# A change to a kernel

A Trainium2 kernel in Tile for eight cores. Each change is traced through the code before it is run; then its result is given, and at the end why.

## The inputs

From the reference program:

~~~python
D_MODEL = 1024
BATCH = 1
SEQ = 512
DEPTH = 2
GRID_W = 64
CTX_LEN = 256
N_MIXERS = 2
N_RWKV = (DEPTH + 1) // 2
N_GLA = DEPTH // 2
NORM_EPS = 1e-6
RWKV_HEAD = 64
RWKV_HEADS = D_MODEL // RWKV_HEAD
DECAY_LORA = 64
ICLR_LORA = 64
GATE_LORA = 128
RWKV_GN_EPS = 64e-5
GLA_HEADS = 4
GLA_QK = D_MODEL // 2
GLA_DK = GLA_QK // GLA_HEADS
GLA_DV = D_MODEL // GLA_HEADS
GLA_GATE_RANK = 16
GLA_GATE_NORM = 16.0
GLA_CHUNK = 64
GLA_CONV_CH = 2 * GLA_QK + D_MODEL
GLA_IN = GLA_CONV_CH + D_MODEL + 2 * GLA_GATE_RANK
CONV_K = 3
PEER_HEADS = 8
N_KEYS = 128
N_EXPERTS = N_KEYS * N_KEYS
PEER_QDIM = 256
PEER_TOPK = 16
PEER_BLOCK = 128
kernel_name = "hybrid_rwkv7_gla_peer_dit"
~~~

The reference program's inputs, by name, type and shape, before any split over the cores:

~~~text
x: bfloat16 [1, 512, 1024]
c: bfloat16 [1, 1024]
ctx: bfloat16 [1, 256, 1024]
c_ctx: bfloat16 [1024]
ada_w: bfloat16 [2, 1024, 6144]
ada_b: bfloat16 [2, 6144]
norm_mix: bfloat16 [2, 1024]
norm_ffn: bfloat16 [2, 1024]
rw_mix: bfloat16 [1, 6, 1024]
rw_w_rkv: bfloat16 [1, 3, 1024, 1024]
rw_w0: bfloat16 [1, 2, 1024]
rw_w1: bfloat16 [1, 2, 1024, 64]
rw_w2: bfloat16 [1, 2, 64, 1024]
rw_a0: bfloat16 [1, 2, 1024]
rw_a1: bfloat16 [1, 2, 1024, 64]
rw_a2: bfloat16 [1, 2, 64, 1024]
rw_g1: bfloat16 [1, 1024, 128]
rw_g2: bfloat16 [1, 128, 1024]
rw_k_k: bfloat16 [1, 1024]
rw_k_a: bfloat16 [1, 1024]
rw_r_k: bfloat16 [1, 16, 64]
rw_ln_w: bfloat16 [1, 1024]
rw_ln_b: bfloat16 [1, 1024]
rw_w_o: bfloat16 [1, 1024, 1024]
gla_w_in: bfloat16 [1, 1024, 3104]
gla_conv: bfloat16 [1, 3, 3, 1, 2048]
gla_gk_up: bfloat16 [1, 2, 16, 512]
gla_gk_b: bfloat16 [1, 2, 512]
gla_head_norm: bfloat16 [1, 256]
gla_w_o: bfloat16 [1, 1024, 1024]
peer_wq: bfloat16 [2, 1024, 2048]
peer_keys: bfloat16 [2, 8, 2, 128, 128]
peer_u: bfloat16 [2, 16384, 1024]
peer_v: bfloat16 [2, 16384, 1024]
final_norm: bfloat16 [1024]
~~~

## The kernel

This version passes the check below. Parts that the changes do not touch are left out, as marked.

~~~python
import concourse.bass as bass
import concourse.tile as tile
from concourse import mybir
F = mybir.dt
ACT = mybir.ActivationFunctionType
ALU = mybir.AluOpType
AX = mybir.AxisListType
GRP = [list(range(8))]
ALL8 = ("core_a", "core_b", "hbm")
KB = 1024
def input_shard_spec():
    return {
# ... lines 13 to 32 left out
class K:
    def __init__(self, tc, ins, outs, big, per, psp):
        self.tc, self.nc, self.ins, self.outs = tc, tc.nc, ins, outs
        self.big, self.per, self.psp = big, per, psp
        self.n = 0
        self.cc = 0
    def b(self, name, shape, dt, off):
        self.n += 1
        return self.big.tile(shape, dt, name=f"{name}_{self.n}", offset=int(off * KB))
    def p(self, name, shape, dt):
        self.n += 1
        return self.per.tile(shape, dt, name=f"{name}_{self.n}")
    def hold(self, off, kb, dep, eng):
        t = self.b("hold", [128, int(kb * 256)], F.float32, off)
        (eng.copy if eng is self.nc.scalar else eng.tensor_copy)(t[0:1, 0:1], dep)
    def ps(self, shape, dt=F.float32):
        self.n += 1
        return self.psp.tile(shape, dt, name=f"ps_{self.n}", tag="ps")
    def dump(self, name, ap, shape, dt):
        if DBG:
            d = self.nc.dram_tensor(name, shape, dt)
            self.nc.sync.dma_start(d.ap() if hasattr(d, "ap") and callable(d.ap) else d[tuple(slice(None) for _ in shape)], ap)
    def gather(self, dst, src, pat):
        tc = self.tc
        with tc.collective(replica_groups=GRP, shared_outs=[dst], sems=1) as cc:
            inc = cc.remote_dma_broadcast_einops(dst, src, remote_sem=cc.sems[0], repeat=pat)
            cc.wait_inc(cc.sems[0], inc, acquire=[dst])
    def a2a(self, dst, src, pat):
        tc = self.tc
        with tc.collective(replica_groups=GRP, shared_outs=[dst], sems=1) as cc:
            inc = cc.remote_dma_broadcast_einops(dst, src, remote_sem=cc.sems[0], rearrange=pat)
            cc.wait_inc(cc.sems[0], inc, acquire=[dst])
    def rsqrt(self, y, x, t, iters=2):
# ... lines 66 to 68 left out
        for _ in range(iters):
# ... lines 70 to 72 left out
    def rstd_cols(self, x, n, off, sc):
        nc = self.nc
        ps = self.ps([128, n])
        for w in range(2):
            sq = self.b("sq", [128, 4, n], F.bfloat16, off + w * n / 128)
# ... lines 78 to 86 left out
    def consts(self):
# ... lines 88 to 90 left out
        g.affine_select(idf[:], idf[:], [[-1, 128]], ALU.not_equal, 1.0, base=0, channel_multiplier=1)
        self.idh = self.p("idh", [128, 128], F.float16)
        v.tensor_copy(self.idh[:], idf[:])
        self.idb = self.p("idb", [128, 128], F.bfloat16)
# ... lines 95 to 97 left out
        self.ones_b = self.p("ones_b", [128, 128], F.bfloat16)
        v.memset(self.ones_b[:], 1.0)
        self.fi = self.p("fi", [128, 128], F.int32)
        g.iota(self.fi[:], [[1, 128]], base=0, channel_multiplier=0)
# ... lines 102 to 113 left out
    def vectors(self):
        nc, I = self.nc, self.ins
        e = nc.sync
        rows = lambda ap: ap.rearrange("(k p) -> k p", p=128)
        self.Wa = self.b("vrows_a", [32, 128], F.bfloat16, 172)
        e.dma_start(self.Wa[0:8, :], rows(I["c"][0]))
        e.dma_start(self.Wa[8:16, :], rows(I["c_ctx"][:]))
# ... lines 121 to 131 stand in the diff
        for r, nm in ((0, "rw_k_k"), (1, "rw_k_a"), (3, "rw_ln_w"), (4, "rw_ln_b")):
            e.dma_start(M[r:r + 1, :], I[nm][:, :])
        e.dma_start(M[2:3, :], I["rw_r_k"][:, :, :].rearrange("a h k -> a (h k)"))
        e.dma_start(M[5:7, :], I["rw_w0"][0])
        e.dma_start(M[7:9, :], I["rw_a0"][0])
    def turn_rows(self, dst, src, n):
        pt = self.ps([128, 128], F.bfloat16)
        self.nc.tensor.transpose(pt[:, 0:n], src[:], self.idb[0:n, 0:n])
        self.nc.vector.tensor_copy(dst, pt[:, 0:n])
    def vectors2(self):
        nc = self.nc
        self.vt = self.p("vt", [128, 104], F.float32)
        self.mt = self.p("mt", [128, 21], F.float32)
        self.turn_rows(self.vt[:, 0:32], self.Wa, 32)
        th = self.p("th", [128, 16], F.float32)
        nc.scalar.activation(th[:], self.vt[:, 0:16], ACT.Tanh, scale=0.5)
        nc.vector.tensor_scalar(th[:], th[:], 0.5, 0.5, ALU.mult, ALU.add)
        self.sc = self.p("sc", [128, 8, 2], F.float16)
        nc.vector.tensor_tensor(self.sc[:].rearrange("p k s -> p s k"), th[:].rearrange("p (s k) -> p s k", s=2),
                                self.vt[:, 0:16].rearrange("p (s k) -> p s k", s=2), ALU.mult)
        self.turn_rows(self.mt[:, 9:21], self.Ma, 12)
# ... lines 153 to 159 stand in the diff
        aw = self.b("adaw", [128, 8, 768], F.bfloat16, off)
        for h in range(4):
            self.nc.sync.dma_start(aw[:, 2 * h:2 * h + 2], self.ins["ada_w"][l, 256 * h:256 * h + 256].rearrange("(k p) e -> p k e", p=128))
        return aw
    def ada_mul(self, l, aw):
        nc = self.nc
        ps = self.ps([128, 12])
# ... lines 167 to 169 left out
        mine = self.mine if l == 0 else self.p("modm", [128, 6, 2], F.float32)
        mine = mine[:, 0:12].rearrange("p (j s) -> p j s", s=2) if l == 0 else mine[:]
        nc.vector.tensor_tensor(mine, ps[:].rearrange("p (j s) -> p j s", s=2),
                                self.mt[:, 9 + 6 * l:15 + 6 * l].unsqueeze(2).to_broadcast([128, 6, 2]), ALU.add)
        mod = self.p("mod", [128, 8, 12], F.float32)
        if l == 0:
            both = self.b("modlora", [128, 8, 204], F.float32, 57)
            self.gather(both[:], self.mine[:], "R p f -> S p R f")
            self.lora1 = both[:, :, 12:204].bitcast(F.bfloat16)
            nc.vector.tensor_copy(mod[:], both[:, :, 0:12])
        else:
            self.gather(mod[:], mine.rearrange("p j s -> p (j s)"), "R p f -> S p R f")
        self.mod[l] = mod[:].rearrange("p r (j s) -> p (r j) s", s=2)
    def modAB(self, l, kind, gcol):
# ... lines 184 to 186 left out
        nc.vector.scalar_tensor_tensor(A[:], m[:, 8 * kind + 8:8 * kind + 16, :], 1.0,
                                       self.vt[:, gcol:gcol + 8].unsqueeze(2).to_broadcast([128, 8, 2]), ALU.add, ALU.mult)
        return A, m[:, 8 * kind:8 * kind + 8, :]
    def load_x(self):
        nc, I = self.nc, self.ins
        pid = nc.sync.partition_id()
        xr = self.xr = self.b("xrows", [100, 1024], F.bfloat16, 168)
        x, c = I["x"][0], I["ctx"][0]
# ... lines 195 to 202 left out
    def stage_in(self):
        nc, v = self.nc, self.nc.vector
        ps = self.ps([128, 8, 128], F.bfloat16)
# ... lines 206 to 209 left out
    def stage_in2(self):
# ... lines 211 to 213 left out
        nc.scalar.copy(xT[:, :, 0:64], xP[:, :, 1:65])
        nc.scalar.copy(xT[:, :, 64:96], xP[:, :, 67:99])
        xn = self.b("xn", [128, 8, 100], F.float32, 42)
        v.tensor_tensor(xn[:], xP[:], rs[:].unsqueeze(1).to_broadcast([128, 8, 100]), ALU.mult)
        self.xn = xn
    def w_rkv(self, j, wts, hs=(0, 1)):
        ws = wts.setdefault(j, [])
        for h in hs:
            w = self.b(f"wrkv{j}{h}", [128, 4, 1024], F.bfloat16, 64 + 16 * j + 8 * h)
            self.nc.sync.dma_start(w[:], self.ins["rw_w_rkv"][0, j, 512 * h:512 * h + 512].rearrange("(k p) e -> p k e", p=128))
            ws.append(w)
    def project0(self, wts):
# ... lines 226 to 229 left out
        for s, (lo, hi) in enumerate(((0, 66), (66, 100))):
            n = hi - lo
            e = nc.gpsimd if s else v
            e.tensor_tensor(hP[:, :, lo:hi], xn[:, :, lo:hi], A[:, :, s:s + 1].to_broadcast([128, 8, n]), ALU.mult)
            e.tensor_tensor(hP[:, :, lo:hi], hP[:, :, lo:hi], B[:, :, s:s + 1].to_broadcast([128, 8, n]), ALU.add)
# ... lines 235 to 239 left out
        for (o, n, c0) in ((0, 64, 1), (64, 32, 67)):
            nc.scalar.copy(hc[:, :, o:o + n], hP[:, :, c0:c0 + n])
# ... lines 242 to 244 left out
        for j in (1, 4, 5, 2, 0, 3):
            t = self.b(f"xj{j}", [128, 8, 96], F.float16, 151 + 1.5 * j if j else 36)
            e = nc.gpsimd if j == 3 else v
            e.tensor_tensor(t[:], xh[:], self.mur[:, 8 * j:8 * j + 8, :], ALU.mult)
            e.tensor_tensor(t[:], t[:], hc[:], ALU.add)
            xj[j] = t
        hid = self.b("hid", [128, 3, 96], F.float16, 112)
        lw = self.lora1
        ps = self.ps([128, 3, 96])
        for q, j in enumerate((1, 4, 5)):
            for k in range(8):
                nc.tensor.matmul(ps[:, q, :], lhsT=lw[:, k, q * 128:q * 128 + 128], rhs=xj[j][:, k, :], start=k == 0, stop=k == 7)
        nc.scalar.activation(hid[:, 0, :], ps[:, 0, :], ACT.Tanh)
        nc.scalar.copy(hid[:, 1, :], ps[:, 1, :])
# ... lines 259 to 267 stand in the diff
        def proj(q, j):
            for half in range(2):
                ps = self.ps([128, 4, 96])
                for s in range(4):
                    S = 4 * half + s
                    for k in range(8):
                        nc.tensor.matmul(ps[:, s, :], lhsT=wts[q][k // 4][:, k % 4, S * 128:S * 128 + 128], rhs=xj[j][:, k, :], start=k == 0, stop=k == 7)
# ... lines 275 to 285 stand in the diff
        g.iota(pi[:], [[0, 128]], base=0, channel_multiplier=1)
        self.mk, self.mg = [], []
        xo = self.xo = self.b("xo", [128, 128], F.int32, 182.5)
        v.tensor_tensor(xo[:], pi[:], self.fi[:], ALU.bitwise_xor)
        for d in range(2):
# ... lines 291 to 295 left out
            self.mk.append(m)
        for d in range(2):
            m = self.p(f"mg{d}", [128, 128], F.uint16)
            v.scalar_tensor_tensor(m[:], xo[:], 64.0, self.mk[d][:, 1, :], ALU.is_lt, ALU.mult)
            self.mg.append(m)
    def levels(self):
        nc, v, g = self.nc, self.nc.vector, self.nc.gpsimd
        th = self.b("lvth", [128, 8, 128], F.float16, 12)
        for j in range(8):
            v.tensor_scalar(th[:, j, :], self.xo[:], float(1 << j), None, ALU.is_ge)
        df = self.b("lvdf", [128, 7, 128], F.float16, 14)
        v.tensor_tensor(df[:], th[:, 1:8, :], th[:, 0:7, :], ALU.subtract)
        self.lvl = []
        for d in range(2):
            lv = self.b(f"lvl{d}", [128, 7, 128], F.float16, 16 + 1.75 * d)
            m = self.b(f"lvm{d}", [128, 128], F.float16, 183 + 0.25 * d)
            v.tensor_copy(m[:], self.mk[1 - d][:, 0, :])
            bc = lambda t: t[:].unsqueeze(1).to_broadcast([128, 7, 128])
            v.tensor_tensor(lv[:], df[:], bc(m), ALU.mult)
            v.tensor_tensor(lv[:], lv[:], bc(self.idh), ALU.add)
            self.lvl.append(lv)
    def rwkv_consts(self):
        nc, v, g = self.nc, self.nc.vector, self.nc.gpsimd
        self.rst = self.b("rst", [128, 768], F.float32, 21.5)
        g.memset(self.rst[:], 1.0)
        g.memset(self.rst[:].rearrange("p (a b) -> p a b", a=6)[:, :, 0:1], 0.0)
# ... lines 322 to 328 stand in the diff
        self.bdr = self.p("hselr", [128, 2], F.float32r)
        v.tensor_copy(self.bdr[:], self.bd[:])
        bt = self.p("bdx", [128, 6, 12], F.float32)
        g.memset(bt[:], 0.0)
        for i in range(6):
            g.tensor_copy(bt[:, i, 2 * i:2 * i + 2], self.bd[:])
        self.E = self.b("E", [12, 6, 128], F.float32r, 24.5)
        for q in range(2):
            ps = self.ps([128, 4, 128])
# ... lines 338 to 350 stand in the diff
        o = dst.rearrange("p (q e t) -> p e q t", e=2, t=128)
        t = t[:].rearrange("p (q e) t -> p e q t", e=2)
        sg = 1 if d == 0 else -1
        for e, op in enumerate((ALU.is_gt, ALU.is_ge)):
            self.nc.gpsimd.affine_select(o[:, e], t[:, e], [[0, 2], [sg, 128]], op, 0.0, base=0, channel_multiplier=-sg)
        self.nc.gpsimd.affine_select(o[:, 0, 1], o[:, 0, 1], [[-1, 128]], ALU.not_equal, 1.0, base=0, channel_multiplier=1)
    def rwkv_zero2(self):
        self.ABD = self.b("ABD", [128, 12, 128], F.float16, 157)
# ... lines 359 to 380 stand in the diff
            aa = self.b(f"aa{d}", [128, 768], F.float32, B_[1])
            for dst, q, wt, col in ((th, 0, self.w2, d), (aa, 1, self.a2, 2 + d)):
                for part, n0 in ((0, 0), (1, 256)):
                    n = 256 if part == 0 else 512
# ... lines 385 to 390 stand in the diff
            if d == 0:
                v.tensor_tensor_scan(c[:], self.rst[:], lw[:], 0.0, ALU.mult, ALU.add)
            else:
                v.tensor_tensor_scan(c[:, ::-1], self.rst[:], lw[:, ::-1], 0.0, ALU.mult, ALU.add)
            c3 = r3(c)
            ref = self.p("ref", [128, 6], F.float32)
            v.tensor_scalar(ref[:], c3[:, :, 127 if d == 0 else 0], 0.5, None, ALU.mult)
            v.tensor_tensor(c3, c3, ref[:].unsqueeze(2).to_broadcast([128, 6, 128]), ALU.subtract)
            E3 = self.b(f"E3{d}", [128, 768], F.float32, B_[4])
# ... lines 400 to 404 left out
            E1 = self.b(f"E1{d}", [128, 768], F.float32, B_[5])
            E2 = self.b(f"E2{d}", [128, 768], F.float32, B_[6])
# ... lines 407 to 410 left out
            g.tensor_tensor(dg[:], bc(self.idf[:], 6), es[:].unsqueeze(2).to_broadcast([128, 6, 128]), ALU.mult)
            a = self.b(f"a{d}", [128, 768], F.float32, B_[0])
            g.tensor_scalar(a[:], aa[:], 0.5, 0.5, ALU.mult, ALU.add)
            kd = self.b(f"kd{d}", [128, 768], F.float32, B_[3])
            v.tensor_scalar(kd[:], aa[:], kah[:], ka1[:], ALU.mult, ALU.add)
            g.tensor_tensor(a[:], a[:], E2[:], ALU.mult)
            KD.append(kd)
            for L, t in ((AA, a), (C, c), (E1s, E1), (E2s, E2), (E3s, E3), (ES, es), (EC, ec), (DG, dg)):
                L.append(t)
    def rwkv(self):
        nc, v, g, s = self.nc, self.nc.vector, self.nc.gpsimd, self.nc.scalar
        KKc, KAc, RKc = (self.mt[:, q:q + 1] for q in range(3))
        rkv = self.rkv[:].rearrange("p r (q t) -> p r q t", q=3)
        hid = self.hida[:].rearrange("p r (q t) -> p r q t", q=3)
        r3 = lambda t: t[:].rearrange("p (a b) -> p a b", a=6)
        bc = lambda ap, n: ap.unsqueeze(1).to_broadcast([128, n, 128])
# ... lines 427 to 430 left out
        base, (AA, C, E1s, E2s, E3s, ES, EC, DG, KD) = self.base, self.dec
        R, Kt, V = (self.b(nm, [128, 768], F.float16, 166 + 1.5 * q) for q, nm in enumerate("rkv"))
        for dst, src in zip(both(V), seq(rkv, 2)):
            s.copy(dst, src)
        QK, KI, BI = [], [], []
        for d in range(2):
            QK.append(self.b(f"QK{d}", [128, 6, 2, 128], F.float32r, (64, 101)[d]))
            KI.append(self.b(f"KI{d}", [128, 6, 128], F.float32r, (70, 107)[d]))
            BI.append(self.b(f"BI{d}", [128, 6, 128], F.float32r, (73, 76)[d]))
# ... lines 440 to 443 left out
        with self.tc.manual_schedule(engines={mybir.EngineType.DVE}):
            for dst, src in zip(both(Kt), seq(rkv, 1)):
                v.tensor_copy(dst, src)
            v.tensor_scalar(kraw[:], Kt[:], KKc, None, ALU.mult)
            s.activation(ksq[:], kraw[:], ACT.Square)
            ps = self.ps([128, 12])
            for i in range(6):
                nc.tensor.matmul(ps[:, 2 * i:2 * i + 2], lhsT=ksq[:, i * 128:i * 128 + 128], rhs=self.bdr[:], start=True, stop=True)
# ... lines 452 to 465 stand in the diff
                    nc.tensor.matmul(ps[:, i, :], lhsT=self.E[:, 3 * q + i, :], rhs=rn[:], start=True, stop=True)
                v.tensor_tensor(kk[:, 384 * q:384 * q + 384], ps[:].rearrange("p a b -> p (a b)"), kraw[:, 384 * q:384 * q + 384], ALU.mult)
# ... lines 468 to 475 stand in the diff
        pv = self.ps([128, 6, 128], F.float16)
        for i in range(6):
            nc.tensor.transpose(pv[:, i, :], V[:, i * 128:i * 128 + 128], self.idh[:])
# ... lines 479 to 499 stand in the diff
                    nc.tensor.matmul(ps[:, 256:512], lhsT=BI[d][hs, i, :], rhs=rhs, start=True, stop=True)
                    if i % 3 == 1:
# ... lines 502 to 545 stand in the diff
            if z < 4:
                ps = self.ps([128, 6, 64])
                for i in range(6):
                    nc.tensor.matmul(ps[:, i, :], lhsT=MKLB[:, 6 * z + i, 0:128], rhs=Vt[:, i, 64 * (z % 2):64 * (z % 2) + 64], start=True, stop=True)
                s.copy(KV[:, 6 * z:6 * z + 6, 64:128], ps[:])
            elif z == 4:
                pb = self.ps([128, 12])
                for i in range(6):
                    nc.tensor.matmul(pb[:, 2 * i:2 * i + 2], lhsT=rks[:, i * 128:i * 128 + 128], rhs=rk[:], start=True, stop=True)
                v.tensor_copy(bon[:], pb[:])
            elif z < 7:
# ... lines 557 to 560 left out
                s.copy(gt[:, 3 * q:3 * q + 3, :], ps[:])
            elif z == 7:
                g.tensor_tensor(wg[:], gt[:], bc(lnr[:, 0, :], 6), ALU.mult)
                g.tensor_tensor(bg[:].rearrange("p i (h c) -> p (i h) c", h=2), Vt[:].rearrange("p i (h c) -> p (i h) c", h=2),
                                bon[:].unsqueeze(2).to_broadcast([128, 12, 64]), ALU.mult)
                g.tensor_tensor(bg[:], bg[:], bc(lnr[:, 1, :], 6), ALU.add)
# ... lines 567 to 572 left out
        def stage_a(j, b):
            px = self.ps([128, 4, 128])
            for i in range(4):
                nc.tensor.matmul(px[:, i, :], lhsT=MKLB[:, 4 * b + i, 256:384], rhs=T[:, 4 * b + i, :], start=True, stop=True)
            v.tensor_tensor(X[:, 4 * b:4 * b + 4, :], px[:], bc(self.lvl[b // 3][:, j, :], 4), ALU.mult)
        def stage_b(j, b):
            if j < 6:
                p1 = self.ps([128, 4, 128])
                for i in range(4):
                    nc.tensor.matmul(p1[:, i, :], lhsT=TT[:, 4 * b + i, :], rhs=X[:, 4 * b + i, :], start=True, stop=True)
            p2 = self.ps([128, 4, 128])
            for i in range(4):
                nc.tensor.matmul(p2[:, i, :], lhsT=X[:, 4 * b + i, :], rhs=TT[:, 4 * b + i, :], start=True, stop=True)
            if j < 6:
                (v.tensor_copy if b % 3 == 0 else s.copy)(T[:, 4 * b:4 * b + 4, :], p1[:])
            s.copy(TT[:, 4 * b:4 * b + 4, :], p2[:])
# ... lines 589 to 596 left out
        for b in range(6):
            ps = self.ps([128, 4, 128])
            for i in range(4):
                nc.tensor.matmul(ps[:, i, :], lhsT=TT[:, 4 * b + i, :], rhs=KV[:, 4 * b + i, :], start=True, stop=True)
# ... lines 601 to 606 left out
        for d in range(2):
            ps = self.ps([128, 6, 64])
            for i in range(6):
                for h in range(2):
                    n = d * 12 + h * 6 + i
                    nc.tensor.matmul(ps[64 * h:64 * h + 64, i, :], lhsT=NUW[:, n, 0:64], rhs=tm[d][1][:, i, 64 * h:64 * h + 64], start=True, stop=True)
# ... lines 613 to 615 left out
            for i in range(6):
                for h in range(2):
                    n = d * 12 + h * 6 + i
                    o = ps[64 * h:64 * h + 64, i, :]
                    nc.tensor.matmul(o, lhsT=tm[d][0][:, i, 64 * h:64 * h + 64], rhs=Vt[:, i, 64 * h:64 * h + 64], start=True, stop=False)
                    nc.tensor.matmul(o, lhsT=tm[d][1][:, i, 64 * h:64 * h + 64], rhs=NUW[:, n, 64:128], start=False, stop=True)
            s.copy(BC[:, 6 * d:6 * d + 6, :], ps[:])
# ... lines 623 to 625 left out
        def q_t(d, q):
            ps = self.ps([128, 3, 128])
            for i in range(3):
                nc.tensor.matmul(ps[:, i, :], lhsT=self.idh[:], rhs=Rd[d][:, 3 * q + i, :], start=True, stop=False, skip_group_check=True)
                for h in range(2):
                    n = d * 12 + h * 6 + 3 * q + i
                    nc.tensor.matmul(ps[64 * h:64 * h + 64, i, :], lhsT=NUW[:, n, 0:64], rhs=MKLB[:, n, 384:512], start=False, stop=True, skip_group_check=True)
            s.copy(QT[:, 6 * d + 3 * q:6 * d + 3 * q + 3, :], ps[:])
        for step in range(5):
            for d in range(2):
# ... lines 636 to 638 left out
                else:
                    ps = self.ps([128, 64])
                    nc.tensor.matmul(ps[:], lhsT=self.ABD[:, a_, :], rhs=S16[:, a_, :], start=True, stop=True)
                    v.scalar_tensor_tensor(S[:, b_, :], S[:, a_, :], EC[d][:, a_ - 6 * d:a_ - 6 * d + 1], BC[:, a_, :], ALU.mult, ALU.add)
                    v.tensor_tensor(S[:, b_, :], S[:, b_, :], ps[:], ALU.add)
                v.tensor_copy(S16[:, b_, :], S[:, b_, :])
                for h in range(2):
                    s.copy(self.SBD[64 * h:64 * h + 64, b_, 64 * h:64 * h + 64], S[64 * h:64 * h + 64, b_, :])
# ... lines 647 to 649 left out
        for q in range(2):
            ps = self.ps([128, 3, 128])
            for i3 in range(3):
                i = 3 * q + i3
                mm = []
                for d in range(2):
                    if order[d][0] != i:
                        mm.append((ps[:, i3, :], QT[:, 6 * d + i, :], self.SBD[:, 6 * d + i, :]))
                    for h in range(2):
                        n = d * 12 + h * 6 + i
                        o = ps[:, i3, 64 * h:64 * h + 64]
                        mm.append((o, MKLB[:, n, 128:256], Vt[:, i, 64 * h:64 * h + 64]))
                        mm.append((o, MKLB[:, n, 384:512], NUW[:, n, 64:128]))
                mm.sort(key=lambda m: -m[0].shape[-1])
                for z, (o, a_, b_) in enumerate(mm):
                    nc.tensor.matmul(o, lhsT=a_, rhs=b_, start=z == 0, stop=z == len(mm) - 1, skip_group_check=True)
            s.copy(Y[:, 3 * q:3 * q + 3, :], ps[:])
        Y12 = Y[:].rearrange("p i (h c) -> p (i h) c", h=2)
        st = self.b("st", [128, 4, 12], F.float32, 95)
        v.tensor_reduce(st[:, 0, :], Y12, AX.X, ALU.add)
        v.tensor_scalar(st[:, 0, :], st[:, 0, :], 1.0 / 64, None, ALU.mult)
        v.tensor_tensor(Y12, Y12, st[:, 0, :].unsqueeze(2).to_broadcast([128, 12, 64]), ALU.subtract)
# ... lines 672 to 675 left out
        v.tensor_reduce(st[:, 1, :], ysq[:].rearrange("p i (h c) -> p (i h) c", h=2), AX.X, ALU.add)
        v.tensor_scalar(st[:, 1, :], st[:, 1, :], 1.0 / 64, 64e-5, ALU.mult, ALU.add)
        self.rsqrt(st[:, 2, :], st[:, 1, :], st[:, 3, :])
        v.tensor_tensor(Y12, Y12, st[:, 2, :].unsqueeze(2).to_broadcast([128, 12, 64]), ALU.mult)
# ... lines 680 to 682 left out
        for i in range(6):
            nc.tensor.transpose(pz[:, i, :], z16[:, i, :], self.idh[:])
        zs = self.b("zs", [128, 8, 96], F.float16, 90.5)
        s.copy(zs[:, :, 64:96], pz[:, 0:2, :].rearrange("p i (o t) -> p (i o) t", t=32))
        v.tensor_copy(zs[:, :, 0:64], pz[:, 2:6, :].rearrange("p i (o t) -> p (i o) t", t=64))
        zr = self.b("zr", [128, 8, 96], F.float16, 110)
        self.a2a(zr[:], zs[:], "R p S f -> S p R f")
# ... lines 690 to 700 left out
    def resid(self, ps, m, q, c0, n):
        nc, v = self.nc, self.nc.vector
        t = self.b("rsd", [128, 4, n], F.float32, 182.5)
        for s_, (lo, hi) in enumerate(((0, 64), (64, 96))):
            lo, hi = max(lo - c0, 0), min(hi - c0, n)
            if lo < hi:
                v.tensor_tensor(t[:, :, lo:hi], ps[:, :, lo:hi], m[:, 4 * q:4 * q + 4, s_:s_ + 1].to_broadcast([128, 4, hi - lo]), ALU.mult)
        x = self.xT[:, 4 * q:4 * q + 4, c0:c0 + n]
        v.tensor_tensor(x, x, t[:], ALU.add)
    def peer_consts(self):
        nc, v, g = self.nc, self.nc.vector, self.nc.gpsimd
        self.code = self.p("code", [128, 54], F.int32)
        self.rects = ((0, 1, 16, 0), (1, 1, 8, 16), (2, 2, 5, 24), (4, 4, 3, 34), (8, 8, 1, 46))
        for a0, na, nb, off in self.rects:
            g.iota(self.code[:, off:off + na * nb].rearrange("p (a b) -> p a b", a=na), [[16, na], [1, nb]], base=16 * a0, channel_multiplier=0)
        sel = self.sel = self.p("sel", [48, 3, 240], F.float16)
        v.memset(sel[:], 0.0)
# ... lines 718 to 724 stand in the diff
    def wq_load(self, l, off, dep):
        nc, v, I = self.nc, self.nc.vector, self.ins
        self.hold(off, 4, dep, nc.gpsimd)
        w = self.b("wqh", [128, 8, 256], F.bfloat16, off)
        nc.sync.dma_start(w[:], I["peer_wq"][l].rearrange("(k p) e -> p k e", p=128))
        kn = self.p("keysn", [128, 2, 128], F.bfloat16)
        nc.sync.dma_start(kn[:], I["peer_keys"][l, 0].rearrange("e n c -> n e c"))
        kT = self.p("kT", [128, 2, 128], F.bfloat16)
        self.wq[l], self.kT[l] = w, kT
        def finish():
            ps = self.ps([128, 2, 128], F.bfloat16)
# ... lines 736 to 739 left out
    def u_load(self, l):
        self.uT = self.b("uT", [128, 16, 8, 128], F.bfloat16, 32)
        for q in range(4):
            self.nc.sync.dma_start(self.uT[:, 4 * q:4 * q + 4], self.ins["peer_u"][l, 512 * q:512 * q + 512, :].rearrange("(i p) (k e) -> p i k e", p=128, e=128))
        self.uj = [lambda eng=0, i=i: self.u_turn(i, eng) for i in range(16)]
    def u_turn(self, i, eng):
        nc, u = self.nc, self.uT
        ps = self.ps([128, 8, 128], F.bfloat16)
        for k in range(8):
            nc.tensor.transpose(ps[:, k, :], u[:, i, k, :], self.idb[:])
        (nc.scalar.copy if eng == 0 else nc.vector.tensor_copy)(u[:, i], ps[:])
    def turn(self, m, eng=0):
        for i in range(m):
            if self.uj:
                self.uj.pop(0)(i % 2 if eng is None else eng)
    def v_load(self, l, eng):
        self.vw = self.b("vw", [128, 16, 1024], F.bfloat16, 64)
        for q in range(4):
            eng.dma_start(self.vw[:, 4 * q:4 * q + 4, :], self.ins["peer_v"][l, 512 * q:512 * q + 512, :].rearrange("(i p) d -> p i d", p=128))
    def norm_h(self, l, kind, gcol, n, off):
# ... lines 760 to 764 left out
        parts = [(s_, lo, hi) for s_, (lo, hi) in enumerate(((0, 64), (64, 96))) if lo < n]
        for s_, lo, hi in parts:
            v.tensor_tensor(xn[:, :, lo:hi], self.xT[:, :, lo:hi], A[:, :, s_:s_ + 1].to_broadcast([128, 8, hi - lo]), ALU.mult)
        v.tensor_tensor(xn[:], xn[:], rs[:].unsqueeze(1).to_broadcast([128, 8, n]), ALU.mult)
        for s_, lo, hi in parts:
            v.tensor_tensor(h[:, :, lo:hi], xn[:, :, lo:hi], B[:, :, s_:s_ + 1].to_broadcast([128, 8, hi - lo]), ALU.add)
        return h
    def peer(self, l, n, tail, during_out=()):
# ... lines 773 to 775 left out
        self.gather(hA[:].rearrange("p r k t -> p r (k t)"), h[:].rearrange("p k t -> p (k t)"), "R p f -> S p R f")
# ... lines 777 to 781 left out
        for q in range(ng):
            for e in range(2):
# ... lines 784 to 786 left out
                (s.copy if e else v.tensor_copy)(qT[:, e, w * q:w * q + w], ps[:].rearrange("p a b -> p (a b)"))
# ... lines 788 to 795 left out
        def fill(m):
            for _ in range(m):
                if jobs:
                    jobs.pop(0)()
        sp = self.b("spk", [128, nb * 2, 128], F.int32, 120)
        v16 = self.b("v16", [128, nb, 2, 16], F.float32, 127)
        for b2 in range(nb // 2):
# ... lines 803 to 806 left out
            v.scalar_tensor_tensor(sp[:, 4 * b2:4 * b2 + 4, :], ps[:].bitcast(F.int32), -128, self.fi[:].unsqueeze(1).to_broadcast([128, 4, 128]),
                                   ALU.bitwise_and, ALU.bitwise_or)
            for i in range(4 * b2, 4 * b2 + 4):
                src = sp[:, i, :].bitcast(F.float32)
                wk = self.b("mrw", [128, 128], F.float32, 128 + 0.5 * (i % 2))
                dst = v16[:, i // 2, i % 2, :]
                v.max(dst[:, 0:8], src)
                v.match_replace(wk[:], dst[:, 0:8], src, -3.0e38)
                v.max(dst[:, 8:16], wk[:])
        if l == 0:
            self.hold(64, 32, qT[0:1, 0, 0:1], g)
# ... lines 818 to 820 left out
        for a0, na, nbb, off in self.rects:
# ... lines 822 to 867 left out
        pt = self.ps([48, nb, 128], F.float16)
# ... lines 869 to 939 left out
    def gla_load(self):
        nc, v, I = self.nc, self.nc.vector, self.ins
# ... lines 942 to 947 left out
        C = I["gla_conv"][0].rearrange("a b o c -> (a b o) c")
# ... lines 949 to 963 left out
        pt = self.ps([128, 32], F.bfloat16)
# ... lines 965 to 979 left out
    def gla(self):
# ... lines 981 to 1064 left out
        for d in range(2):
# ... lines 1066 to 1085 left out
            pt = self.ps([128, 6, 128], F.float16)
# ... lines 1087 to 1093 left out
        pt = self.ps([128, 6, 128], F.float16)
# ... lines 1095 to 1108 left out
        for z in range(12):
            for d in range(2):
                ch, S, kt = order[d][z], Sst[d], KT[d]
                if z >= 4:
                    s.copy(S16[:, d, ch - 4, :], S[:, z % 2, :])
# ... lines 1114 to 1123 left out
        for d in range(2):
# ... lines 1125 to 1127 left out
            v.copy_predicated(AT[:, d, :, :], self.mg[d][:].unsqueeze(1).to_broadcast([128, 4, 128]), ps[:])
        src = self.b("osg", [128, 8, 2, 64], F.float16, 140)
# ... lines 1130 to 1132 left out
        v.tensor_scalar(src[:, :, 1, :], tg[:].rearrange("p (a b) -> p a b", a=8), self.hn2, None, ALU.mult)
        po = self.ps([128, 4, 128])
        for i in range(4):
            mm = []
            for d in range(2):
                mm.append((po[:, i, :], Vt[:, 2 + i, :], AT[:, d, i, :]))
            for d in range(2):
                for e in range(2):
                    ch = 2 * i + e
                    mm.append((po[:, i, 64 * e:64 * e + 64], S16[:, d, ch, :], qdec[d][:, 64 * ch:64 * ch + 64]))
            for z, (o, a_, b_) in enumerate(mm):
                nc.tensor.matmul(o, lhsT=a_, rhs=b_, start=z == 0, stop=z == len(mm) - 1, skip_group_check=True)
        s.copy(src[:, :, 0, :], po[:].rearrange("p i (e t) -> p (i e) t", e=2))
        rcv = self.b("org", [128, 8, 2, 64], F.float16, 146)
        self.a2a(rcv[:].rearrange("p r e t -> p r (e t)"), src[:].rearrange("p o e t -> p o (e t)"), "R p S f -> S p R f")
        on = self.b("on", [128, 8, 64], F.float32, 156)
# ... lines 1149 to 1151 left out
        ps = self.ps([128, 4, 64])
# ... lines 1153 to 1157 left out
        y, t = (self.b(nm, [128, 4, 64], F.float32, 153 + i) for i, nm in enumerate(("ysg", "ttg")))
# ... lines 1159 to 1161 left out
        v.tensor_tensor(zr[:].rearrange("p (a e) t -> p a e t", e=2), on[:].rearrange("p (a e) t -> p a e t", e=2),
                        y[:].unsqueeze(2).to_broadcast([128, 4, 2, 64]), ALU.mult)
        self.out_proj(zr, self.wo1, 64, 1)
    def final(self, hf, oc):
# ... lines 1166 to 1170 left out
        v.tensor_tensor(xn[:], x, self.vt[:, 48:56].unsqueeze(2).to_broadcast([128, 8, 32]), ALU.mult)
        rs = self.rstd_cols(x, 32, o + 1, o + 2)
        xb = self.b("xbf", [128, 8, 32], F.bfloat16, o + 4)
        v.tensor_tensor(xb[:], xn[:], rs[:].unsqueeze(1).to_broadcast([128, 8, 32]), ALU.mult)
        ps = self.ps([128, 2, 128], F.bfloat16)
# ... lines 1176 to 1178 left out
        mine = self.b("fmine", [128, 256], F.bfloat16, o + 5)
        s.copy(mine[:], ps[:].rearrange("p a b -> p (a b)"))
        allo = self.b("fall", [128, 8, 256], F.bfloat16, o + 6)
        self.gather(allo[:], mine[:], "R p f -> S p R f")
# ... lines 1183 to 1186 left out
def kernel(tc, ins, outs):
    nc = tc.nc
    with tc.sbuf_pool(name="per", bufs=1) as per, tc.sbuf_pool(name="big", bufs=1) as big, tc.psum_pool(name="psp", bufs=8) as psp:
        k = K(tc, ins, outs, big, per, psp)
# ... lines 1191 to 1195 left out
        k.load_x()
        k.vectors()
        aw0 = k.ada_load(0, 0)
        k.mine = k.p("mod_lora", [128, 204], F.float32)
        lm = k.mine[:, 12:204].bitcast(F.bfloat16)
# ... lines 1201 to 1218 stand in the diff
        nc.sync.dma_start(k.w2[:], ins["rw_w2"][0].rearrange("d r e -> (d r) e"))
        nc.sync.dma_start(k.a2[:], ins["rw_a2"][0].rearrange("d r e -> (d r) e"))
        nc.sync.dma_start(k.g2[:], ins["rw_g2"][0])
        lrow = k.p("lrow", [1, 256], F.bfloat16)
# ... lines 1223 to 1237 stand in the diff
        nc.vector.tensor_copy(k.hg[:, 2:6, :].rearrange("p i (o t) -> p i o t", t=64), hid[:, :, 2, 0:64].rearrange("p (i o) t -> p i o t", i=4))
        k.rwkv_zero2()
        onesb = k.p("onesb", [1, 128], F.bfloat16)
        nc.vector.memset(onesb[:], 1.0)
        ps = k.ps([128, 256])
        nc.tensor.matmul(ps[:], lhsT=onesb[:], rhs=lrow[:], start=True, stop=True)
        k.lnr = k.p("lnr", [128, 2, 128], F.float32)
        nc.scalar.copy(k.lnr[:].rearrange("p a b -> p (a b)"), ps[:])
        k.hold(32, 32, k.rkv[0:1, 0, 0:1], nc.gpsimd)
# ... lines 1247 to 1256 left out
~~~

## The check

Each version is built for the chip and then run in the instruction-level simulator with its race detector on. The run must end, and the outputs must be finite and agree with the reference within bounds. A version can fail by a data race, a semaphore race, a deadlock, NaN or inf, wrong values, a read of memory that it has not written, or a refusal by the build. The simulator fills memory that was never written with NaN and refuses most reads of bytes that still belong to an earlier tile. Tile gives a tile its slot at its first write; tiles of one tag take their slots in the order in which the code first writes them, while other ready work may be reordered; a deadlock over slots is found when the kernel is built.

## Change 1, to the kernel above

~~~diff
--- before.py
+++ after.py
@@ -121,11 +121,12 @@
         self.Ma = self.b("mrows_a", [12, 128], F.bfloat16, 173)
         e.dma_start(self.Ma[:], I["ada_b"][:, :].rearrange("l (j p) -> (l j) p", p=128))
         e.dma_start(self.Wa[16:32, :], I["norm_mix"][:, :].rearrange("l (k p) -> (l k) p", p=128))
+    def vectors_mix(self):
+        self.Wb = self.b("vrows_b", [72, 128], F.bfloat16, 172.5)
+        self.nc.sync.dma_start(self.Wb[24:72, :], self.ins["rw_mix"][0].rearrange("j (k p) -> (j k) p", p=128))
     def vectors_late(self):
         nc, I = self.nc, self.ins
         e = nc.sync
-        self.Wb = self.b("vrows_b", [72, 128], F.bfloat16, 172.5)
-        e.dma_start(self.Wb[24:72, :], I["rw_mix"][0].rearrange("j (k p) -> (j k) p", p=128))
         e.dma_start(self.Wb[0:16, :], I["norm_ffn"][:, :].rearrange("l (k p) -> (l k) p", p=128))
         e.dma_start(self.Wb[16:24, :], I["final_norm"][:].rearrange("(k p) -> k p", p=128))
         M = self.Mb = self.b("mrows_b", [9, 128], F.bfloat16, 173.5)
@@ -153,7 +154,7 @@
     def vectors3(self):
         self.turn_rows(self.vt[:, 32:104], self.Wb, 72)
         self.turn_rows(self.mt[:, 0:9], self.Mb, 9)
-        self.mur = self.b("mur", [128, 48, 96], F.float16, 127)
+        self.mur = self.b("mur", [128, 48, 96], F.float16, 166)
         for j in (1, 4, 5, 2, 0, 3):
             self.nc.scalar.copy(self.mur[:, 8 * j:8 * j + 8, :], self.vt[:, 56 + 8 * j:64 + 8 * j].unsqueeze(2).to_broadcast([128, 8, 96]))
     def ada_load(self, l, off):
@@ -259,9 +260,9 @@
         tg = self.b("tg", [128, 96], F.float32, 113)
         nc.scalar.activation(tg[:], ps[:, 2, :], ACT.Tanh, scale=0.5)
         v.tensor_scalar(hid[:, 2, :], tg[:], 0.5, 0.5, ALU.mult, ALU.add)
-        self.hold(72, 8, hid[0:1, 2, 0:1], v)
+        self.hold(64, 16, hid[0:1, 2, 0:1], v)
         self.hidr = hid[0:1, 2, 0:1]
-        self.w_rkv(0, wts, (1,))
+        self.w_rkv(0, wts)
         hida = self.hida = self.b("hida", [128, 8, 288], F.float16, 117.5)
         self.gather(hida[:], hid[:].rearrange("p q t -> p (q t)"), "R p f -> S p R f")
         src = self.b("rkvs", [128, 8, 3, 96], F.float16, 122.5)
@@ -275,11 +276,12 @@
                 nc.scalar.copy(src[:, 4 * half:4 * half + 4, q, :], ps[:])
         with self.tc.manual_schedule(engines={mybir.EngineType.PE}):
             proj(1, 2)
-            self.decays()
+            ta = self.decay_mul()
             proj(2, 3)
             proj(0, 0)
         rkv = self.rkv = self.b("rkvr", [128, 8, 288], F.float16, 113)
         self.a2a(rkv[:], src[:].rearrange("p s q t -> p s (q t)"), "R p S f -> S p R f")
+        self.decays(ta)
     def masks(self):
         nc, v, g = self.nc, self.nc.vector, self.nc.gpsimd
         pi = self.pi = self.b("pi", [128, 128], F.int32, 182)
@@ -322,7 +324,6 @@
     def rwkv_consts2(self):
         nc, v, g = self.nc, self.nc.vector, self.nc.gpsimd
         self.bd = self.p("hsel", [128, 2], F.float32)
-        g.tensor_copy(self.bd[0:1, 0:1], self.hidr)
         g.memset(self.bd[:], 0.0)
         g.memset(self.bd[0:64, 0:1], 1.0)
         g.memset(self.bd[64:128, 1:2], 1.0)
@@ -338,13 +339,14 @@
             for i in range(3):
                 nc.tensor.transpose(ps[0:12, i, :], bt[:, 3 * q + i, :], self.idf[:])
             nc.scalar.copy(self.E[:, 3 * q:3 * q + 3, :], ps[0:12, 0:3, :])
-    def rwkv_zero(self):
+    def rwkv_zero(self, starts):
         g = self.nc.gpsimd
-        self.MKLB = self.b("MKLB", [128, 24, 512], F.float16, 127)
-        for z in range(8):
-            m = self.MKLB[:, 3 * z:3 * z + 3, :]
+        if 0 not in starts:
+            self.MKLB = self.b("MKLB", [128, 24, 512], F.float16, 127)
+        for n in starts:
+            m = self.MKLB[:, n:n + (1 if n in (0, 23) else 2), :]
             g.memset(m.rearrange("p a b -> p (a b)").bitcast(F.int32), 0)
-            g.tensor_copy(m[:, :, 256:384], self.idh[:].unsqueeze(1).to_broadcast([128, 3, 128]))
+            g.tensor_copy(m[:, :, 256:384], self.idh[:].unsqueeze(1).to_broadcast([128, m.shape[1], 128]))
     def mask_pool(self, d, dst, ps, off):
         t = self.b("pwt", [128, 4, 128], F.float32, off)
         self.nc.scalar.copy(t[:].rearrange("p a b -> p (a b)"), ps[:])
@@ -359,22 +361,19 @@
         self.SBD = self.b("SBD", [128, 12, 128], F.float16, 160)
         for t in (self.ABD, self.SBD):
             self.nc.gpsimd.memset(t[:].rearrange("p a b -> p (a b)").bitcast(F.int32), 0)
-    def decays(self):
-        nc, v, g, s, mt = self.nc, self.nc.vector, self.nc.gpsimd, self.nc.scalar, self.mt
+    def decay_mul(self):
+        nc, v, s, mt = self.nc, self.nc.vector, self.nc.scalar, self.mt
         KAc = mt[:, 1:2]
         hid = self.hida[:].rearrange("p r (q t) -> p r q t", q=3)
-        r3 = lambda t: t[:].rearrange("p (a b) -> p a b", a=6)
-        bc = lambda ap, n: ap.unsqueeze(1).to_broadcast([128, n, 128])
         seq = lambda x, q: (x[:, :, q, 64:96], x[:, :, q, 0:64])
         half = self.p("half", [128, 4], F.float32)
         v.tensor_scalar(half[:], mt[:, 5:9], 0.5, None, ALU.mult)
-        ka1 = self.p("ka1", [128, 1], F.float32)
+        ka1 = self.ka1 = self.p("ka1", [128, 1], F.float32)
         v.tensor_scalar(ka1[:], KAc, -0.5, 1.0, ALU.mult, ALU.add)
-        kah = self.p("kah", [128, 1], F.float32)
+        kah = self.kah = self.p("kah", [128, 1], F.float32)
         v.tensor_scalar(kah[:], KAc, 0.5, None, ALU.mult)
-        c1 = -0.5 * 0.6065306597126334
         base = self.base = ([80, 83, 86, 89, 92, 95, 98], [0, 3, 6, 9, 12, 175, 178])
-        AA, C, E1s, E2s, E3s, ES, EC, DG, KD = self.dec = [[] for _ in range(9)]
+        out = []
         for d in range(2):
             B_ = base[d]
             th = self.b(f"th{d}", [128, 768], F.float32, B_[0])
@@ -385,6 +384,18 @@
                     ps = self.ps([128, n])
                     nc.tensor.matmul(ps[:], lhsT=wt[64 * d:64 * d + 64, :], rhs=seq(hid, q)[part][64 * d:64 * d + 64], start=True, stop=True)
                     s.activation(dst[:, n0:n0 + n], ps[:], ACT.Tanh, bias=half[:, col:col + 1], scale=0.5)
+            out.append((th, aa))
+        return out
+    def decays(self, ta):
+        nc, v, g, s = self.nc, self.nc.vector, self.nc.gpsimd, self.nc.scalar
+        r3 = lambda t: t[:].rearrange("p (a b) -> p a b", a=6)
+        bc = lambda ap, n: ap.unsqueeze(1).to_broadcast([128, n, 128])
+        base, ka1, kah = self.base, self.ka1, self.kah
+        c1 = -0.5 * 0.6065306597126334
+        AA, C, E1s, E2s, E3s, ES, EC, DG, KD = self.dec = [[] for _ in range(9)]
+        for d in range(2):
+            B_ = base[d]
+            th, aa = ta[d]
             lw = self.b(f"lw{d}", [128, 768], F.float32, B_[2])
             v.tensor_scalar(lw[:], th[:], c1, c1, ALU.mult, ALU.add)
             c = self.b(f"c{d}", [128, 768], F.float32, B_[3])
@@ -452,14 +463,16 @@
             for dst, src in zip(both(R), seq(rkv, 0)):
                 v.tensor_copy(dst, src)
             v.tensor_tensor(KD[0][:], KD[0][:], Kt[:], ALU.mult)
+            v.tensor_tensor(KI[0][:], r3(KD[0]), r3(E2s[0]), ALU.mult)
+            v.tensor_tensor(QK[0][:, :, 1, :], r3(R), r3(E1s[0]), ALU.mult)
             v.tensor_scalar(ss[:, 0, :], ps[:], 1e-24, None, ALU.max)
             self.rsqrt(ss[:, 1, :], ss[:, 0, :], ss[:, 2, :])
             pt = self.ps([12, 128])
             nc.tensor.transpose(pt[:], ss[:, 1, :], self.idf[:])
             rn = self.b("rn", [12, 128], F.float32r, 173)
             s.copy(rn[:], pt[:])
-            v.tensor_tensor(KI[0][:], r3(KD[0]), r3(E2s[0]), ALU.mult)
-            v.tensor_tensor(QK[0][:, :, 1, :], r3(R), r3(E1s[0]), ALU.mult)
+            v.tensor_tensor(KD[1][:], KD[1][:], Kt[:], ALU.mult)
+            v.tensor_tensor(KI[1][:], r3(KD[1]), r3(E2s[1]), ALU.mult)
             for q in range(2):
                 ps = self.ps([128, 3, 128])
                 for i in range(3):
@@ -468,8 +481,6 @@
             v.tensor_tensor(QK[0][:, :, 0, :], r3(kk), r3(E3s[0]), ALU.mult)
             v.tensor_tensor(BI[0][:], r3(AA[0]), r3(kk), ALU.mult)
             g.tensor_tensor(BI[1][:], r3(AA[1]), r3(kk), ALU.mult)
-            v.tensor_tensor(KD[1][:], KD[1][:], Kt[:], ALU.mult)
-            v.tensor_tensor(KI[1][:], r3(KD[1]), r3(E2s[1]), ALU.mult)
             v.tensor_tensor(QK[1][:, :, 1, :], r3(R), r3(E1s[1]), ALU.mult)
             v.tensor_tensor(QK[1][:, :, 0, :], r3(kk), r3(E3s[1]), ALU.mult)
         Vt = self.b("Vt", [128, 6, 128], F.float16, 173.5)
@@ -479,21 +490,35 @@
         s.copy(Vt[:], pv[:])
         KV = self.b("KV", [128, 24, 128], F.float16, 112)
         MKLB = self.MKLB
-        Rd, tm = [], []
-        for d in range(2):
-            rd = self.b(f"Rd{d}", [128, 6, 128], F.float16, 118 + 1.5 * d)
-            g.tensor_tensor(rd[:], QK[d][:, :, 1, :].bitcast(F.float32), ES[d][:].unsqueeze(2).to_broadcast([128, 6, 128]), ALU.mult)
-            Rd.append(rd)
-        ksum = self.b("ksum", [128, 768], F.float32, 86)
-        g.tensor_tensor(ksum[:], KD[0][:], KD[1][:], ALU.add)
-        rks = self.b("rks", [128, 768], F.float16, 181)
-        g.tensor_tensor(rks[:], ksum[:], R[:], ALU.mult)
-        for d in range(2):
-            n0 = d * 12
+        T = self.b("T", [128, 24, 128], F.float16, 80)
+        TT = self.b("TT", [128, 24, 128], F.float16, 86)
+        X = self.b("X", [128, 24, 128], F.float16, 92)
+        tm = [[self.b(f"tm{d}{q}", [128, 6, 128], F.float16, 121 + 3 * d + 1.5 * (q - 1)) for q in (1, 2)] for d in range(2)]
+        def tm_part(d, q, w):
+            src = (QK, KI, BI)[q][d]
+            ps = self.ps([128, 3, 128])
+            for i in range(3):
+                lhs = src[:, 3 * w + i, 0, :] if q == 0 else src[:, 3 * w + i, :]
+                nc.tensor.matmul(ps[:, i, :], lhsT=lhs, rhs=DG[d][:, 3 * w + i, :], start=True, stop=True)
+            if q:
+                s.copy(tm[d][q - 1][:, 3 * w:3 * w + 3, :], ps[:])
+            else:
+                for h in range(2):
+                    a0 = 12 * d + 6 * h + 3 * w
+                    s.copy(KV[:, a0:a0 + 3, 0:64], ps[:, :, 64 * h:64 * h + 64])
+        def t_start(w):
+            d, sl = w // 2, slice(6 * w, 6 * w + 6)
+            v.tensor_tensor(TT[:, sl, :], MKLB[:, sl, 256:384], bc(self.lvl[1 - d][:, 0, :], 6), ALU.mult)
+            pt = self.ps([128, 6, 128], F.float16)
+            for i in range(6):
+                nc.tensor.transpose(pt[:, i, :], TT[:, 6 * w + i, :], self.idh[:])
+            s.copy(T[:, sl, :], pt[:])
+        for d in range(2):
+            parts = [(q, w) for q in (1, 2, 0) for w in range(2)]
             for h in range(2):
                 hs = slice(64 * h, 64 * h + 64)
-                for i in range(6):
-                    n = n0 + 6 * h + i
+                for z, i in enumerate((1, 0, 4, 2, 3, 5)):
+                    n = 12 * d + 6 * h + i
                     ps = self.ps([128, 512])
                     rhs = QK[d][hs, i, :, :].rearrange("p a b -> p (a b)")
                     nc.tensor.matmul(ps[:, 0:256], lhsT=KI[d][hs, i, :], rhs=rhs, start=True, stop=True)
@@ -502,44 +527,29 @@
                         self.mask_pool(d, MKLB[:, n, :], ps, 3 + 2 * (i // 3))
                     else:
                         v.copy_predicated(MKLB[:, n, :], self.mk[d][:].rearrange("p a b -> p (a b)"), ps[:])
-        for d in range(2):
-            n0 = d * 12
-            tmd = []
-            for q, src in ((1, KI[d]), (2, BI[d]), (0, QK[d])):
-                m = None if q == 0 else self.b(f"tm{d}{q}", [128, 6, 128], F.float16, 121 + 3 * d + 1.5 * (q - 1))
-                for w in range(2):
-                    ps = self.ps([128, 3, 128])
-                    for i in range(3):
-                        lhs = src[:, 3 * w + i, 0, :] if q == 0 else src[:, 3 * w + i, :]
-                        nc.tensor.matmul(ps[:, i, :], lhsT=lhs, rhs=DG[d][:, 3 * w + i, :], start=True, stop=True)
-                    if q == 0:
-                        for h in range(2):
-                            a0 = n0 + 6 * h + 3 * w
-                            s.copy(KV[:, a0:a0 + 3, 0:64], ps[:, :, 64 * h:64 * h + 64])
-                    else:
-                        s.copy(m[:, 3 * w:3 * w + 3, :], ps[:])
-                if q:
-                    tmd.append(m)
-            tm.append(tmd)
+                    if z % 2:
+                        tm_part(d, *parts.pop(0))
+                if d + h:
+                    t_start(2 * d + h - 1)
+        t_start(3)
+        Rd = []
+        for d in range(2):
+            rd = self.b(f"Rd{d}", [128, 6, 128], F.float16, 118 + 1.5 * d)
+            g.tensor_tensor(rd[:], QK[d][:, :, 1, :].bitcast(F.float32), ES[d][:].unsqueeze(2).to_broadcast([128, 6, 128]), ALU.mult)
+            Rd.append(rd)
+        ksum = self.b("ksum", [128, 768], F.float32, 9)
+        g.tensor_tensor(ksum[:], KD[0][:], KD[1][:], ALU.add)
+        rks = self.b("rks", [128, 768], F.float16, 181)
+        g.tensor_tensor(rks[:], ksum[:], R[:], ALU.mult)
         self.wo = self.b("wo", [128, 8, 1024], F.bfloat16, 0)
         nc.sync.dma_start(self.wo[:], self.ins["rw_w_o"][0].rearrange("(k p) e -> p k e", p=128))
-        T = self.b("T", [128, 24, 128], F.float16, 80)
-        TT = self.b("TT", [128, 24, 128], F.float16, 86)
-        X = self.b("X", [128, 24, 128], F.float16, 92)
-        for w in range(4):
-            d, sl = w // 2, slice(6 * w, 6 * w + 6)
-            v.tensor_tensor(TT[:, sl, :], MKLB[:, sl, 256:384], bc(self.lvl[1 - d][:, 0, :], 6), ALU.mult)
-            pt = self.ps([128, 6, 128], F.float16)
-            for i in range(6):
-                nc.tensor.transpose(pt[:, i, :], TT[:, 6 * w + i, :], self.idh[:])
-            s.copy(T[:, sl, :], pt[:])
         aw1 = self.ada_load(1, 64)
         fin = self.wq_load(0, 28, rks[0:1, 0:1])
         gt = self.b("gt", [128, 6, 128], F.float32, 76)
         wg = self.b("wg", [128, 6, 128], F.float32, 104)
         bg = self.b("bg", [128, 6, 128], F.float32, 107)
         rk = self.p("rkbd", [128, 2], F.float16)
-        bon = self.p("bon", [128, 12], F.float32)
+        bon = self.bon = self.p("bon", [128, 12], F.float32)
         lnr = self.lnr
         v.tensor_scalar(rk[:], self.bd[:], RKc, None, ALU.mult)
         def side(z):
@@ -718,7 +728,7 @@
         for e in range(3):
             g.affine_select(sel[:, e, 112:128], sel[:, e, 112:128], [[-1, 16]], ALU.not_equal, 1.0, base=-16 * e, channel_multiplier=1)
         self.ihr = self.p("ihr", [128, 128, 16], F.float16)
-        g.tensor_copy(self.ihr[0:1, 0, 0:1], self.MKLB[0:1, 0, 0:1])
+        g.tensor_copy(self.ihr[0:1, 0, 0:1], self.bon[0:1, 0:1])
         g.tensor_copy(self.ihr[:], self.ih[:].unsqueeze(2).to_broadcast([128, 128, 16]))
         self.ia = self.p("ia", [128, 16, 16], F.float16)
         v.tensor_copy(self.ia[:], self.ih[:, 0:16].unsqueeze(2).to_broadcast([128, 16, 16]))
@@ -1201,18 +1211,20 @@
         nc.sync.dma_start(lm[:, 0:128].rearrange("p (d e) -> p d e", d=2), ins["rw_w1"][0].rearrange("d p e -> p d e"))
         nc.sync.dma_start(lm[:, 128:256].rearrange("p (d e) -> p d e", d=2), ins["rw_a1"][0].rearrange("d p e -> p d e"))
         nc.sync.dma_start(lm[:, 256:384], ins["rw_g1"][0])
-        k.vectors_late()
+        k.vectors_mix()
         wts = {}
         k.w_rkv(1, wts, (0,))
+        k.vectors_late()
         k.vectors2()
         k.stage_in()
         k.ada_mul(0, aw0)
         k.stage_in2()
         k.flags()
         k.rwkv_consts()
+        k.rwkv_consts2()
+        k.vectors3()
         k.masks()
-        k.levels()
-        k.vectors3()
+        k.rwkv_zero((11, 14, 17, 20, 23))
         k.w2 = k.p("w2", [128, 128], F.bfloat16)
         k.a2 = k.p("a2", [128, 128], F.bfloat16)
         k.g2 = k.p("g2", [128, 128], F.bfloat16)
@@ -1223,15 +1235,14 @@
         nc.sync.dma_start(lrow[:, 0:128], ins["rw_ln_w"][:, :])
         nc.sync.dma_start(lrow[:, 128:256], ins["rw_ln_b"][:, :])
         k.hold(88, 24, k.mine[0:1, 0:1], nc.scalar)
-        k.hold(64, 8, k.mine[0:1, 0:1], nc.scalar)
         k.w_rkv(1, wts, (1,))
         k.w_rkv(2, wts)
-        k.w_rkv(0, wts, (0,))
         k.project0(wts)
-        k.hold(127, 24, k.hidr, nc.gpsimd)
         k.hold(157, 6, k.hidr, nc.gpsimd)
-        k.rwkv_zero()
-        k.rwkv_consts2()
+        nc.gpsimd.tensor_copy(k.MKLB[0:1, 0, 0:1], k.hidr)
+        k.rwkv_zero((0, 2, 5, 8))
+        k.hold(14, 2, k.hidr, nc.vector)
+        k.levels()
         hid = k.hida[:].rearrange("p r (q t) -> p r q t", q=3)
         k.hg = k.p("hg", [128, 6, 128], F.float16)
         nc.vector.tensor_copy(k.hg[:, 0:2, :].rearrange("p i (o t) -> p i o t", t=32), hid[:, :, 2, 64:96].rearrange("p (i o) t -> p i o t", i=2))
~~~

### Trace

1. The diff, hunk by hunk.
 - vectors: `Wb` (172.5) and its rw_mix DMA move into `vectors_mix`.
 - vectors3: `mur` moves from 127 to 166.
 - project0: the hold at 72 becomes 64..80, and both halves of `w_rkv(0)` load there. `decays` splits into `decay_mul` and `decays(ta)`.
 - rwkv_consts2: the `hidr` copy is dropped.
 - rwkv_zero: it zeroes listed blocks of `MKLB` (127..151).
 - decays: `ka1`, `kah` and `base` pass through self, and th/aa through `ta`.
 - rwkv, DVE block: KI, QK and KD products are reordered.
 - rwkv, later: T (80), TT (86) and X (92) are declared earlier; `tm_part` and `t_start` interleave; Rd, ksum and rks move later, and `ksum` goes from 86 to 9. `bon` goes on self.
 - peer_consts: the dependency becomes `bon`.
 - kernel: calls are reordered, and `levels` follows project0 behind `hold(14, 2, k.hidr, nc.vector)`.

2. Wb. Does anything read or write it before it exists? `k.vectors_mix()` runs before `k.vectors_late()`, which fills rows 0:16 and 16:24; rows 24:72 come from rw_mix. All 72 rows are written before `turn_rows(self.vt[:, 32:104], self.Wb, 72)`. Closed.

3. mur at 166. Its size is 48*96*2 = 9216 bytes, so 166..175. It covers xrows (168..170), Wa, Wb, Ma and Mb (172..173.75). Those are read by stage_in, vectors2 and the two `turn_rows` lines that precede mur's first write. Its readers are the six xj products; R, Kt, V, rn and Vt come after them. E1 of d=1 starts at 175, exactly at its end. Closed on the printed lines.

4. wts[0]. `w_rkv(0, wts)` appends halves 0 and 1 under key 0, at 64 and 72. `proj(0, 0)` reads `wts[0][k // 4]`, indices 0 and 1, so the list has the right length. Tile orders the DMA behind the hold on 64..80. Closed.

5. MKLB coverage. Which of the 24 blocks stay unwritten? The first call starts at 11, 14, 17, 20, 23 and zeroes 11-12, 14-15, 17-18, 20-21, 23. The second starts at 0, 2, 5, 8 and zeroes 0, 2-3, 5-6, 8-9. Left are 1, 4, 7, 10, 13, 16, 19, 22: exactly n = 12d+6h+i with i = 1 or 4. Those go through `mask_pool`, whose affine_select writes e = 0 and 1 over q = 0, 1 and all t, the whole 512 columns. `copy_predicated` meets only zeroed blocks. The memset slices are contiguous over n, and `m.shape[1]` is 1 or 2, matching the broadcast. The one-element copy of hidr into block 0 is overwritten by the memset. Closed.

6. decay_mul and decays. `self.ka1`, `self.kah` and `self.base` are set in the first and read in the second; `ta[d]` holds (th, aa). The scan, `c`, and the later `kd = self.b(f"kd{d}", [128, 768], F.float32, B_[3])` keep their places. For d=1, B_ = [0, 3, 6, 9, 12, 175, 178], so KD[1] occupies 9..12 and E31 12..15; for d=0, KD[0] occupies 89..92.

7. levels after project0. lvth (12..14) and lvdf (14..15.75) overlap E31 (12..15), which is now declared earlier in the code. Must one wait on the other for ever? A slot is given at the first write; the hold depends only on hidr, which is ready before the hida gather ends, while E31 needs that gather. The hold and levels can therefore take 12..16 first and release it. If E31 came first, its reads by QK[1] do not need lvl. A possible concern, not certain.

8. The DVE block. `KI[0]` needs KD[0] after its Kt product, which stands above it; `KD[1]` is multiplied before KI[1]; R is copied before QK[0]. The old later copies of those lines are removed, so nothing is multiplied twice. Closed.

9. tm_part counts. Per d, parts has 6 entries; z = 1, 3, 5 in each of two h loops pops 6. `t_start` runs for 0, 1, 2 and then 3. t_start(0) is issued at d=0, h=1, after blocks 0..11 are written, and reads 0..5; t_start(3) reads 18..23. Closed for values.

10. TT at 86. 24*128*2 = 6144 bytes, so 86..92, over lw0 and KD[0] (89..92). KD[0] is still read by `g.tensor_tensor(ksum[:], KD[0][:], KD[1][:], ALU.add)`, now traced after t_start(0) first writes TT. So TT's first write waits for the ksum instruction. That needs ksum to be issued early by reordering; ksum itself does not read TT, so this alone need not close a cycle.

11. ksum. `ksum = self.b("ksum", [128, 768], F.float32, 9)` is 3072 bytes, so 9..12. Which tile owns those bytes? Step 6: KD[1], at exactly 9..12. Is KD[1] dead by then? The instruction that first writes ksum has KD[1] as its second input. ksum gets its slot only when KD[1] is released, and the release depends on all of KD[1]'s accessors, this add among them. The add therefore waits for its own completion. Before the change ksum stood at 86, over lw0 (B_[2] of d=0), which is dead by then; the new offset lands on an operand instead.

12. Can reordering or a renamed tile break this? KD[1] is one tile: created in decays, appended by `KD.append(kd)`, scaled in place, read by KI[1] and by ksum. No copy is made, and ksum is a separate tile object, not a view of it. No order of other work frees 9..12 before the add. rks reads ksum, `wq_load` takes rks as its dependency, and TT (step 10) also waits on the add through KD[0], so most of the rest is stuck behind it.

13. Remaining places. `rks` at 181..182.5 is unchanged; `bon` is written by side(4) and named on self; rwkv_consts2 no longer needs hidr, and its memset fills bd. Nothing else fails ahead of step 11.

14. Weighing. The overlap in step 11 is certain on every schedule, since one instruction both needs the slot and holds its previous owner. Steps 7 and 10 are only possible. The slot cycle should be found when the kernel is built, before any value is computed, so the forecast is a deadlock over ksum's slot.

Verdict before the run: it deadlocks (chance of passing: 6 in 100).

### Result

The version deadlocked.

~~~text
concourse.bass_interp.DeadlockException: Deadlock detected!
Tile hold_127_757 (needed by I-758, InstTensorCopy from kernel.py::47) is waiting for a slot of tag 'offset=14336 bytes=2048 bufs=1 align_bytes=32' of pool 'big' (bufs=1); live tiles on the bytes of that tag's free slots: E31_118_728.
Tile lvth_128_759 (needed by I-760, InstTensorScalarPtr from kernel.py::307) is waiting for a slot of tag 'offset=12288 bytes=2048 bufs=1 align_bytes=32' of pool 'big' (bufs=1); live tiles on the bytes of that tag's free slots: E31_118_728.
Tile ksq_152_812 (needed by I-820, InstActivation from kernel.py::459) is waiting for a slot of tag 'offset=185344 bytes=3072 bufs=1 align_bytes=32' of pool 'big' (bufs=1); live tiles on the bytes of that tag's free slots: lvm0_131_771, lvm1_133_776, xo_49_327.
If tiles on the same bytes must be live at the same time, give one of them other bytes, for example with offset= or a larger ring window.
Core 0, ins I-769, InstTensorTensor from kernel.py::309 deadlocked waiting for instruction I-761, InstTensorScalarPtr from kernel.py::307 to complete in instruction I-769
Core 0, ins I-769, InstTensorTensor from kernel.py::309 deadlocked waiting for instruction I-765, InstTensorScalarPtr from kernel.py::307 to complete in instruction I-769
Core 0, ins I-769, InstTensorTensor from kernel.py::309 deadlocked waiting for instruction I-758, InstTensorCopy from kernel.py::47 to start in instruction I-769
Core 0, ins I-773, InstTensorTensor from concourse/ke
~~~

## Trying a fix

The message, cut at its end, has hold_127 (14..16) and lvth (12..14) waiting for E31 (12..15), and ksq (181..184) waiting for lvm0, lvm1 and xo. `self.decays(ta)` writes E31 before `k.hold(14, 2, k.hidr, nc.vector)` and `k.levels()`, and Tile keeps overlapping first writes in program order, against step 7. E31 is last read for `QK[1][:, :, 0, :]`, which needs kk, hence ksq; ksq needs xo and the lvm tiles, which end only with levels. Moving levels behind project0 closes this cycle. One repair is to trace levels before E31 and still behind hidr; that keeps the offsets. Step 11's slip, not in the printed message, is real too: ksum at 9 replaces KD[1], which its first write reads. Summing in place in KD[1] needs no bytes.

~~~diff
--- before.py
+++ after.py
@@ -282,4 +282,6 @@
         rkv = self.rkv = self.b("rkvr", [128, 8, 288], F.float16, 113)
         self.a2a(rkv[:], src[:].rearrange("p s q t -> p s (q t)"), "R p S f -> S p R f")
+        self.hold(14, 2, self.hidr, v)
+        self.levels()
         self.decays(ta)
     def masks(self):
@@ -538,8 +540,7 @@
             g.tensor_tensor(rd[:], QK[d][:, :, 1, :].bitcast(F.float32), ES[d][:].unsqueeze(2).to_broadcast([128, 6, 128]), ALU.mult)
             Rd.append(rd)
-        ksum = self.b("ksum", [128, 768], F.float32, 9)
-        g.tensor_tensor(ksum[:], KD[0][:], KD[1][:], ALU.add)
+        g.tensor_tensor(KD[1][:], KD[0][:], KD[1][:], ALU.add)
         rks = self.b("rks", [128, 768], F.float16, 181)
-        g.tensor_tensor(rks[:], ksum[:], R[:], ALU.mult)
+        g.tensor_tensor(rks[:], KD[1][:], R[:], ALU.mult)
         self.wo = self.b("wo", [128, 8, 1024], F.bfloat16, 0)
         nc.sync.dma_start(self.wo[:], self.ins["rw_w_o"][0].rearrange("(k p) e -> p k e", p=128))
@@ -1242,6 +1243,4 @@
         nc.gpsimd.tensor_copy(k.MKLB[0:1, 0, 0:1], k.hidr)
         k.rwkv_zero((0, 2, 5, 8))
-        k.hold(14, 2, k.hidr, nc.vector)
-        k.levels()
         hid = k.hida[:].rearrange("p r (q t) -> p r q t", q=3)
         k.hg = k.p("hg", [128, 6, 128], F.float16)
~~~

Levels now needs only masks and hid, so it releases 12..16, xo and the lvm tiles before E31 and ksq need them. The in-place add follows KI[1]'s read and needs no new slot; it frees KD[0] for TT. The add is traced after t_start(0) but depends on nothing there, so it can be issued ahead. The risk is a further overlap in left-out lines, likely where DG and kk lie, that the first deadlock hid. Chance of passing: 72 in 100.

The patched version passed the check.

The run confirms that calling `self.levels()` before `self.decays(ta)` removes the cycle; the patched version was not run on a chip. It cures the fault and keeps the hold on `hidr`, for whose bytes `lvdf` waits, but gives up tracing levels after `decays`, so `E31` now waits for the scratch of levels. The in-place sum mends the other place; no run tested it alone, so its need is not proven. The forecast's places for `DG` and `kk` were a guess at left-out lines.

## Why change 1 failed

The rule that decides is Tile's for overlapping tiles placed by offset: first writes keep program order, each waiting for the last use of the earlier tile. Before the change `k.levels()` stood ahead of `k.project0(wts)`, which calls `decays`, so the same offsets were safe: the scratch of levels was finished without anything that came after it. A tile whose first write reads the previous owner of its bytes breaks the same rule alone.

On a chip. The build stops while the instructions are being ordered, so no program exists and nothing reaches a chip.

The trace in hindsight. The forecast was right, by a wrong cause: steps 11 and 14 blame `ksum`, which the printed part of the message does not name. Step 7 had the real overlap and dropped it. Its "The hold and levels can therefore take 12..16 first" is false, since `E31` is written first in program order. Its "its reads by QK[1] do not need lvl" leaves out what `kk` needs. Step 13's "Nothing else fails ahead of step 11" is false: `levels` blocks. Step 14's "Steps 7 and 10 are only possible" is false for step 7.

The `ksum` self-wait of step 11 is sound by the code, but no run showed it alone. The patched version has no `ksum` tile.

To carry over. When a call is moved behind code that allocates fixed offsets, list the live tiles on its scratch bytes, and follow each one's last reader through the bytes that reader's inputs need, back to the moved call's own tiles.
